# A change to a kernel

A Trainium2 kernel in raw Bass. Each change is traced through the code before it is run; then its result is given, and at the end why.

## The inputs

From the reference program:

~~~python
D_MODEL = 1024
BATCH = 1
SEQ = 1024
DEPTH = 1
DEC_BATCH = 8
DEC_SEQ = 8
PAST_LEN = 1024
PAGE_SIZE = 128
C_CONV = D_MODEL // 2
HEAD_DIM = 64
N_HEADS = D_MODEL // (2 * HEAD_DIM)
N_KV_HEADS = N_HEADS // 2
GROUP = N_HEADS // N_KV_HEADS
N_IDX_HEADS = 16
IDX_DIM = 64
TOPK_MAX = 256
Q_BLOCK = 128
CONV_WIDTH = 31
ROPE_THETA = 500000.0
ROPE_FRACTION = 4
D_MIX = C_CONV + N_HEADS * HEAD_DIM
D_FF = -(-(8 * D_MODEL) // (3 * 256)) * 256
IN_SPLIT_SIZES = (C_CONV, C_CONV, N_HEADS * HEAD_DIM, N_KV_HEADS * HEAD_DIM,
                  N_KV_HEADS * HEAD_DIM, N_IDX_HEADS * IDX_DIM, IDX_DIM)
D_IN = sum(IN_SPLIT_SIZES) + N_IDX_HEADS
kernel_name = 'hymba_conformer_dsa_decoder_step'
_drawn_inputs = setup_inputs
def setup_inputs(seed: int = 0) -> dict:
    key = jax.random.key(seed)
    ks = jax.random.split(key, 24)
    f32 = jnp.float32
    n_pages = PAST_LEN // PAGE_SIZE
    n_used = DEC_BATCH * n_pages
    n_pool = n_used + n_used // 4
    def nrm(k, shape, scale=1.0):
        return jax.random.normal(k, shape, f32) * scale
    page_table = jax.random.permutation(ks[0], n_pool)[:n_used].reshape(DEC_BATCH, n_pages).astype(jnp.int32)
    return {
        'x_prompt': nrm(ks[1], (BATCH, SEQ, D_MODEL)),
        'x_sample': nrm(ks[2], (DEC_BATCH, DEC_SEQ, D_MODEL)),
        'cache_k': nrm(ks[3], (DEPTH, n_pool, PAGE_SIZE, N_KV_HEADS, HEAD_DIM)),
        'cache_v': nrm(ks[4], (DEPTH, n_pool, PAGE_SIZE, N_KV_HEADS, HEAD_DIM)),
        'cache_idx_k': nrm(ks[5], (DEPTH, n_pool, PAGE_SIZE, IDX_DIM)),
        'state_conv': nrm(ks[6], (DEPTH, DEC_BATCH, CONV_WIDTH - 1, C_CONV), 0.5),
        'page_table': page_table,
        'attn_norm_g': 1.0 + nrm(ks[7], (DEPTH, D_MODEL), 0.1),
        'w_in': nrm(ks[8], (DEPTH, D_MODEL, D_IN), D_MODEL ** -0.5),
        'q_norm_g': 1.0 + nrm(ks[9], (DEPTH, HEAD_DIM), 0.1),
        'k_norm_g': 1.0 + nrm(ks[10], (DEPTH, HEAD_DIM), 0.1),
        'conv_dw_w': nrm(ks[11], (DEPTH, CONV_WIDTH, C_CONV), CONV_WIDTH ** -0.5),
        'conv_dw_b': nrm(ks[12], (DEPTH, C_CONV), 0.01),
        'conv_ln_g': 1.0 + nrm(ks[13], (DEPTH, C_CONV), 0.1),
        'conv_ln_b': nrm(ks[14], (DEPTH, C_CONV), 0.01),
        'w_out': nrm(ks[15], (DEPTH, D_MIX, D_MODEL), D_MIX ** -0.5),
        'ffn_norm_g': 1.0 + nrm(ks[16], (DEPTH, D_MODEL), 0.1),
        'w_gate': nrm(ks[17], (DEPTH, D_MODEL, D_FF), D_MODEL ** -0.5),
        'w_up': nrm(ks[18], (DEPTH, D_MODEL, D_FF), D_MODEL ** -0.5),
        'w_down': nrm(ks[19], (DEPTH, D_FF, D_MODEL), D_FF ** -0.5),
    }
def setup_inputs(seed=0):
    import zlib
    import numpy as np
    out = dict(_drawn_inputs(seed))
    spreads = {}
    factors = {'q_norm_g': 5.734, 'conv_dw_b': 6.399, 'conv_ln_b': 8.0}
    for name, (base, spread) in spreads.items():
        noise = np.random.default_rng([zlib.crc32(name.encode()), seed]).standard_normal(out[name].shape)
        drawn = base * np.exp(spread * noise) if base else spread * noise
        out[name] = __import__('jax').numpy.asarray(drawn.astype(out[name].dtype))
    for name, factor in factors.items():
        out[name] = (out[name] * factor).astype(out[name].dtype)
    return out
~~~

## The kernel

This version passes the check below. Parts that the changes do not touch are left out, as marked.

~~~python
from contextlib import ExitStack
import numpy as np
import concourse.bass as bass
from concourse import mybir
F32 = mybir.dt.float32
F32R = mybir.dt.float32r
BF16 = mybir.dt.bfloat16
I32 = mybir.dt.int32
ALU = mybir.AluOpType
ACT = mybir.ActivationFunctionType
AX_X = mybir.AxisListType.X
P = 128
D = 1024
S = 1024
NS, TS = 8, 8
PAST, PAGE = 1024, 128
NPG = PAST // PAGE
C = 512
NH, NKV, HD = 8, 4, 64
NI, ID = 16, 64
TOPK = 256
W = 31
F = 2816
KT = D // P
CT = C // P
SR = NS * TS
ROWS = S + SR
NT = S // P + 1
SAMPLE = NT - 1
SKEYS = PAST + TS
FIRST = TOPK // P
NSEL = S // P - FIRST
U_VAL, U_GATE, Q_AT, KV_AT = 0, C, 2 * C, 2 * C + NH * HD
QI_AT = KV_AT + 2 * NKV * HD
KI_AT = QI_AT + NI * ID
KIW = ID + NI
FAR = -2.0e38
TAKEN = -3.0e38
DROP = -1.0e30
RMS_EPS, LN_EPS = 1e-6, 1e-5
# ... lines 41 to 46 stand in the diff
CHUNKS = [ALL, SEL, SEL, ALL, ALL, ALL, ALL]
BASE = [sum(len(c) for c in CHUNKS[:i]) for i in range(8)]
# ... lines 49 to 56 stand in the diff
def cols_of(t):
    return slice(t * P, t * P + rows_of(t))
def acc_at(t):
# ... lines 60 to 64 left out
K_ID, K_TRI, K_COS, K_SIN = 0, P, 2 * P, 2 * P + NT * 16
# ... lines 66 to 68 left out
K_GQ = K_NEW + TS
K_GK = K_GQ + HD
K_CW = K_GK + HD
K_CB = K_CW + CT * W
# ... lines 73 to 76 left out
K_END = K_FEW + NSEL + 1
# ... lines 78 to 80 left out
    after = np.arange(P)[None, :] > np.arange(P)[:, None]
# ... lines 82 to 104 left out
def decoder_program(nc, A, O):
    ctx = ExitStack()
    with ctx:
        def sb(name, shape, dt=F32):
            return ctx.enter_context(nc.sbuf_tensor(name, shape, dt))
        def sem(name):
            return ctx.enter_context(nc.semaphore(name))
        hi_t = sb("hi_t", [P, KT, ROWS], F32R)
        lo_t = sb("lo_t", [P, KT, ROWS], F32R)
# ... lines 114 to 126 left out
        kin_t = sb("kin_t", [ID, SR])
# ... lines 128 to 135 left out
        s_hi = sb("s_hi", [P, NSEL + 1])
        s_w = sb("s_w", [P, HALVINGS, NSEL + 1])
        s_mid = sb("s_mid", [P, NSEL + 1])
        s_cnt = sb("s_cnt", [P, NSEL + 1])
        s_few = sb("s_few", [P, NSEL + 1])
        s_up = sb("s_up", [P, NSEL + 1])
        s_add = sb("s_add", [P, NSEL + 1])
        s_m8 = sb("s_m8", [P, NSEL + 1, 8])
        s_eq = sb("s_eq", [P, 2, NSEL + 1, 8])
        s_thr = sb("s_thr", [P, 2, NSEL + 1])
# ... lines 146 to 151 left out
        def at(name, off, shape, dt=F32):
            return nc.alloc_sbuf_tensor_at(name, shape, dt, offset=arena + off)
# ... lines 154 to 159 left out
        qi_tok = at("qi_tok", 0, [P, NSEL + 1, D])
        qi_t = at("qi_t", 28672, [P, 2, 8, P])
        ki_t = at("ki_t", 36864, [P, S])
        acc = at("acc", 40960, [P, acc_at(S // P)])
        sacc = at("sacc", 57856, [SR, SKEYS])
# ... lines 165 to 172 stand in the diff
        k_t = at("k_t", 20512, [P, 2, ROWS])
        qst = at("qst", 29760, [P, 3, NH * HD])
        hsq = at("hsq", 35904, [P, NH * HD])
        hsq_k = at("hsq_k", 20512, [P, NT, NKV * HD])
        rt_k = at("rt_k", 20512, [P, 2, NT * NKV * 16])
        left = at("left", 20512, [P, 2, SKEYS])
        k_tok = at("k_tok", 61984, [P, NT, NKV * HD])
        PU = W - 1
# ... lines 181 to 188 stand in the diff
        sm = at_w("sm", 12288, [P, 4, S])
        pt = at_w("pt", 28672, [P, 2, S])
        o_tok = at_w("o_tok", 36864, [P, NH * HD])
        ysq = at_w("ysq", 38912, [P, CT, 384])
        lnd = at_w("lnd", 45056, [P, 3, P])
        kt_b = [at("kt_b0", 29216, [P, 2, SKEYS]), at("kt_b1", 50944, [P, 2, SKEYS])]
        v_b = [at("v_b0", 37472, [P, NPG, NKV * HD]), at("v_b1", 59200, [P, NPG, NKV * HD])]
        p_s = at("p_s", 45664, [P, SKEYS])
        pt_s = at("pt_s", 67392, [P, NPG + 1, P])
        o_s = at("o_s", 72000, [P, NKV * HD])
        v_new = at("v_new", 0, [TS, NS, NKV * HD])
        q_blk = at("q_blk", 11296, [P, NS, 2, SR])
# ... lines 201 to 206 left out
        f_hi = at("f_hi", 36864, [P, 2, ROWS], F32R)
        f_lo = at("f_lo", 45568, [P, 2, ROWS], F32R)
# ... lines 209 to 212 left out
        ps = ctx.enter_context(nc.psum_tensor("ps", [P, 8, 512], F32))
        def wide(b, n, r=slice(0, P)):
            return ps[r, b:b + -(-n // 512), :].rearrange("p a b -> p (a b)")[:, 0:n]
# ... lines 216 to 228 left out
        split_lo = sem("split_lo")
        w_used = sem("w_used")
        proj_done = sem("proj_done")
        proj_evac = sem("proj_evac")
# ... lines 233 to 240 left out
        wall_ready = sem("wall_ready")
        qit_ps = sem("qit_ps")
        qit_ready = sem("qit_ready")
# ... lines 244 to 250 stand in the diff
        sidx_mm = sem("sidx_mm")
        srelu_done = sem("srelu_done")
        sw_mm = sem("sw_mm")
# ... lines 254 to 259 left out
        kt_ps = sem("kt_ps")
        kt_ready = sem("kt_ready")
        masks_ready = sem("masks_ready")
        u_mm = sem("u_mm")
        glu_sig = sem("glu_sig")
        glu_mul = sem("glu_mul")
# ... lines 266 to 272 left out
        ulast_ready = sem("ulast_ready")
        cst_ready = sem("cst_ready")
# ... lines 275 to 330 left out
        stores = sem("stores")
        fence_pool = sem("fence_pool")
        fence_dve = sem("fence_dve")
        ident = kf[:, K_ID:K_ID + P]
# ... lines 335 to 344 left out
        def _(sp):
# ... lines 346 to 359 left out
            def load_unit(n):
                if n >= RAW:
                    sp.wait_ge(split_lo, n - RAW + 1)
                dst = w_raw[:, n % RAW, :]
                if n < N_QI:
                    dst = dst[:, 0:KT * KIW].rearrange("p (k n) -> p k n", k=KT)
                elif N_U <= n < N_OUT:
                    dst = dst.rearrange("p (k n) -> p k n", k=KT)
# ... lines 368 to 385 left out
            for o in range(3, NT):
                load_x(o)
            sp.dma_start(O["conv_sample"][:, 0:PU - TS, :], A["state"][:, TS:PU, :]).then_inc(cst_out, 16)
# ... lines 389 to 405 stand in the diff
                sp.wait_ge(q_out[r], 48)
# ... lines 407 to 413 stand in the diff
                if i >= 2:
                    sp.wait_ge(qt_ps, i - 1)
                r = rows_of(i)
                sp.dma_start(q_ld[0:r, i % 2, :], q_scr[i, 0:r, :]).then_inc(q_in[i % 2], 16)
            def load_keys(b):
                if b >= 2:
                    sp.wait_ge(sqk_done, b // 2)
                for j in range(NPG):
                    pg = sp.value_load(pages[0:1, b * NPG + j:b * NPG + j + 1], min_val=0,
                                       max_val=ck.shape[0] - 1)
                    sp.dma_start(kt_b[b % 2][:, :, j * PAGE:(j + 1) * PAGE],
                                 ck[bass.ds(pg, 1)].rearrange("o (a p) s -> p (o a) s", a=2)
                                 ).then_inc(sk_in[b % 2], 16)
            def load_values(b):
                if b >= 2:
                    sp.wait_ge(spv_done, b - 1)
                for j in range(NPG):
                    pg = sp.value_load(pages[0:1, b * NPG + j:b * NPG + j + 1], min_val=0,
# ... lines 432 to 438 left out
            sp.wait_ge(mixc_lo, len(BLOCKS))
# ... lines 440 to 459 left out
            with sp.Fori(0, FG) as g:
                for j in range(6):
                    sp.wait_ge(split_lo, g * 6 + (N_FFN + j - RAW + 1))
# ... lines 463 to 469 left out
            for o in range(NT):
# ... lines 471 to 473 left out
                sp.dma_start(dst, x1[0:rows_of(t), t, :]).then_inc(stores, 16)
            sp.wait_ge(stores, 16 * (6 + NT))
        @block.gpsimd
        def _(pool):
# ... lines 478 to 482 left out
            def used(n):
                if n == 0:
                    return proj_done, BASE[1]
                if N_U <= n < N_OUT:
                    return u_mm, 3 * (n - N_U + 1)
                c, i = divmod(n - N_QI, 4) if n < N_U else divmod(n - N_OUT, 4)
                late = 0 if n < N_U else 4
                return (w_used, 3 * (c + late) + i + 1) if i < 3 else (proj_done, BASE[c + late + 2])
            def split(n):
                w = width(n)
                pool.wait_ge(raw_in[n % RAW], 16 * (n // RAW + 1))
                if n >= SLOTS:
                    pool.wait_ge(*used(n - SLOTS))
                pool.tensor_copy(w_hi[:, n % SLOTS, 0:w], w_raw[:, n % RAW, 0:w]).then_inc(split_hi, 1)
                pool.wait_ge(split_hi, n + 1)
                pool.tensor_tensor(w_lo[:, n % SLOTS, 0:w], w_raw[:, n % RAW, 0:w],
                                   w_hi[:, n % SLOTS, 0:w].bitcast(F32), ALU.subtract).then_inc(split_lo, 1)
# ... lines 500 to 511 left out
            def query_inverses(o):
                r = rows_of(ALL[o])
                pool.wait_ge(head_ms, o + 2)
                pool.tensor_tensor(hs[0:r, 2 + o % 2, :], hs[0:r, o % 2, :], half_neg[0:r, 0:NH], ALU.pow
# ... lines 516 to 531 stand in the diff
                pool.tensor_tensor(lnr[:, 3 * k:3 * k + 3], lnr[:, 3 * k:3 * k + 3], half_neg[:, 0:3],
                                   ALU.pow).then_inc(lnr_ready, 1)
            pool.wait_ge(mixc_lo, len(BLOCKS))
            pool.wait_ge(qblk_ready, 1)
            for n in range(25, 33):
                split(n)
            for o in range(NT):
                row_rs(NT + o, rows_of(ALL[o]), D)
            for j in range(6):
                split(N_FFN + j)
            with pool.Fori(0, FG - 1) as g:
                for j in range(6):
# ... lines 544 to 555 left out
                    pool.tensor_tensor(w_lo[:, slot, :], w_raw[:, raw, :], w_hi[:, slot, :].bitcast(F32),
                                       ALU.subtract).then_inc(split_lo, 1)
        @block.tensor
        def _(pe):
            def unit(n, k, width_):
                s = slice(k * width_, (k + 1) * width_)
                return w_hi[:, n % SLOTS, s], w_lo[:, n % SLOTS, s]
            def three(out, a_hi, a_lo, b_hi, b_lo, first, last):
                pe.matmul(out, a_hi, b_hi, start=first, stop=False)
                pe.matmul(out, a_hi, b_lo, start=False, stop=False)
                return pe.matmul(out, a_lo, b_hi, start=False, stop=last)
# ... lines 567 to 584 left out
            def project(c, n0, width_, evac):
# ... lines 586 to 589 left out
                for gi, group in enumerate(groups):
                    for t in group:
                        before = last_in_bank(c, t)
                        if before is not None:
                            pe.wait_ge(evac, before)
                    for k in range(KT):
                        n = n0 + k // per
                        if gi == 0 and k % per == 0:
                            pe.wait_ge(split_lo, n + 1)
# ... lines 599 to 615 left out
            pe.wait_ge(proj_evac, BASE[3])
# ... lines 617 to 620 left out
            pe.transpose(ps[0:NI, 5, SR:2 * SR], wi_tok[0:SR, SAMPLE, :], ident[0:SR, 0:SR]).then_inc(kit_ps, 1)
            pe.wait_ge(kit_ready, 6)
            pe.matmul(ps[:, 5, 0:SR], kf[0:NI, K_E:K_E + P], wts[:, :], start=True, stop=True).then_inc(wx_done, 1)
            pe.wait_ge(wall_ready, 1)
            def index_transposes(i):
                pe.wait_ge(qi_ready, 2 * (NSEL + 1))
# ... lines 627 to 631 left out
                mm.then_inc(qit_ps, 1)
            index_transposes(0)
            for i in range(NSEL):
                keys = (FIRST + i + 1) * P
                pe.wait_ge(qit_ready, 2 * i + 2)
                for h in range(NI):
                    n = i * NI + h
                    if n >= 3:
                        pe.wait_ge(relu_done, n - 2)
                    half = slice((h % 2) * ID, (h % 2 + 1) * ID)
# ... lines 642 to 646 left out
                    if h == 3 and i + 1 < NSEL:
                        index_transposes(i + 1)
            pe.wait_ge(qit_ready, 2 * NSEL)
            for h in range(NI):
                mm = pe.transpose(ps[0:ID, 6 + h // 8, (h % 8) * SR:(h % 8 + 1) * SR],
                                  qi_tok[0:SR, NSEL, h * ID:(h + 1) * ID], ident[0:SR, 0:SR])
# ... lines 653 to 655 left out
            KB = [(0, 512), (512, 1024), (1024, SKEYS)]
            def weigh(b):
                pe.wait_ge(srelu_done, b + 1)
                for j, (a, z) in enumerate(KB):
                    mm = pe.matmul(ps[0:SR, 3 + j, 0:z - a], w_all[:, b, :], rl[:, b % 2, a:z],
# ... lines 661 to 673 stand in the diff
            weigh(NS - 1)
# ... lines 675 to 681 stand in the diff
                    pe.transpose(ps[:, 2 * p + t // 4, (t % 4) * P:(t % 4 + 1) * P],
                                 k_tok[:, t, p * P:(p + 1) * P], ident)
            for p in range(2):
# ... lines 685 to 712 stand in the diff
            def query_transposes(i):
                pe.wait_ge(q_in[i % 2], 16 * (i // 2 + 1))
                if i > 1:
# ... lines 716 to 718 left out
                for j in range(4):
                    mm = pe.transpose(ps[:, 7, j * P:j * P + r], q_ld[0:r, i % 2, j * P:(j + 1) * P], ident[0:r, 0:r])
                mm.then_inc(qt_ps, 1)
            def head(h):
                g = h // 2
# ... lines 724 to 729 stand in the diff
                    pe.wait_ge(sm_done, n - 1)
                kh, pair, j = head(h)
                half = slice(kh * HD, (kh + 1) * HD)
                keys = (i + 1) * P
                for a in range(0, keys, 512):
                    w = min(512, keys - a)
                    mm = pe.matmul(ps[:, 2 * (n % 2) + a // 512, 0:w], q_t[half, i % 2, j, :],
                                   k_t[half, pair, a:a + w], start=True, stop=True)
                mm.then_inc(qk_done, 1)
            def turn(n):
# ... lines 740 to 745 left out
                for s in range(i + 1):
                    mm = pe.transpose(ps[:, 4 + s // 4, (s % 4) * P:(s % 4 + 1) * P],
                                      sm[:, n % 4, s * P:(s + 1) * P], ident)
# ... lines 749 to 760 left out
            def output_transposes(i):
                pe.wait_ge(o_ready, i + 1)
                pe.wait_ge(qt_ready, min(i + 2, S // P + 1))
                if sum(v < NH * (i + 1) + 3 for v in LN_AT) // 3 > 0:
                    pe.wait_ge(yn_ready, sum(v < NH * (i + 1) + 3 for v in LN_AT) // 3)
# ... lines 766 to 768 left out
            def layer_norm_sum(v):
                k = v // 3
                a, z = BLOCKS[k]
# ... lines 772 to 774 left out
                if v % 3 == 0:
                    pe.wait_ge(qt_ready, min(S // P + 1, (LN_AT[v] - 5) // NH + 2))
                    pe.wait_ge(mixa_hi, (LN_AT[v] - 3) // NH)
                    pe.wait_ge(mixa_lo, (LN_AT[v] - 3) // NH)
# ... lines 779 to 791 left out
                else:
                    pe.wait_ge(lnd_ready, k + 1)
                    for t in range(3 * k, 3 * k + 3):
                        r = rows_of(t)
                        mm = pe.matmul(ps[:, 7, t * P - a:t * P - a + r], ones[0:r, :], lnd[0:r, t % 3, 0:r],
# ... lines 797 to 812 stand in the diff
            output_transposes(S // P - 1)
            pe.wait_ge(mixa_hi, S // P)
            pe.wait_ge(mixa_lo, S // P)
            def sample_scores(pr):
                for par in range(2):
                    b = 2 * pr + par
                    pe.wait_ge(sk_in[par], 16 * NPG * (pr + 1))
# ... lines 820 to 825 left out
                    for j, (a, z) in enumerate(KB):
# ... lines 827 to 832 left out
            def turn_outputs(pr):
# ... lines 834 to 836 left out
                for p in range(2):
                    mm = pe.transpose(ps[:, 7, p * P:(p + 1) * P], o_s[:, p * P:(p + 1) * P], ident)
                mm.then_inc(sot_ps, 1)
            sample_scores(0)
            for pr in range(NS // 2):
# ... lines 842 to 853 left out
                for par in range(2):
                    b = 2 * pr + par
                    pe.wait_ge(sv_in[par], 16 * NPG * (pr + 1))
# ... lines 857 to 865 left out
            pe.wait_ge(sot_ready, NS // 2)
# ... lines 867 to 876 left out
            with pe.Fori(0, FG) as g:
                for c in range(2):
                    for gu in range(2):
                        n = N_FFN + 2 * c + gu
                        pe.wait_ge(split_lo, g * 6 + (n + 1))
# ... lines 882 to 891 left out
                pe.wait_ge(split_lo, g * 6 + (N_FFN + 6))
# ... lines 893 to 905 left out
        def _(act):
# ... lines 907 to 931 left out
            for o, t in enumerate(CHUNKS[0]):
                r = rows_of(t)
                act.wait_ge(proj_done, BASE[0] + o + 1)
                act.activation(kiw[0:r, t, :], ps[0:r, 4 if t == SAMPLE else t, 0:KIW], ACT.Copy
                               ).then_inc(proj_evac, 1)
            act.wait_ge(kiw_ready, 1)
            act.dma_start(O["ki_prompt"].rearrange("(t p) d -> p t d", p=P), kiw[:, 0:SAMPLE, 0:ID]).then_inc(stores, 16)
            act.dma_start(O["ki_sample"], kiw[0:SR, SAMPLE, 0:ID]).then_inc(stores, 16)
            for c in (1, 2):
                for o, t in enumerate(CHUNKS[c]):
                    r = rows_of(t)
                    act.wait_ge(proj_done, BASE[c] + o + 1)
                    act.activation(qi_tok[0:r, t - FIRST, (c - 1) * 512:c * 512],
                                   ps[0:r, 4 if t == SAMPLE else t, :], ACT.Copy).then_inc(proj_evac, 1)
            act.wait_ge(kit_ps, 1)
            for b in range(2):
                for half in range(2):
                    act.activation(ki_t[half * ID:(half + 1) * ID, b * 512:(b + 1) * 512], ps[0:ID, 6 + b, :],
                                   ACT.Copy).then_inc(kit_ready, 1)
            act.activation(kin_t[:, :], ps[0:ID, 5, 0:SR], ACT.Copy).then_inc(kit_ready, 1)
            act.activation(wts[:, :], ps[0:NI, 5, SR:2 * SR], ACT.Copy).then_inc(kit_ready, 1)
            def take_index_queries(i):
                act.wait_ge(qit_ps, i + 1)
                for b in range(2):
                    act.activation(qi_t[:, i % 2, 4 * b:4 * b + 4, :],
                                   ps[:, 6 + b, :].rearrange("p (j c) -> p j c", j=4), ACT.Copy
                                   ).then_inc(qit_ready, 1)
            take_index_queries(0)
            for i in range(NSEL):
                keys = (FIRST + i + 1) * P
                for h in range(NI):
                    n = i * NI + h
# ... lines 964 to 966 left out
                    act.activation(rl[:, n % 2, 0:keys], wide(2 * (n % 3), keys), ACT.Relu).then_inc(relu_done, 1)
                    if h == 8 and i + 1 < NSEL:
                        take_index_queries(i + 1)
            act.wait_ge(qist_ps, 1)
            for b in range(2):
                for hh in range(2):
                    ins = act.activation(
                        qis_t[:, :, 8 * b + 4 * hh:8 * b + 4 * hh + 4, :].rearrange("p b h t -> p h b t"),
                        ps[0:ID, 6 + b, hh * 256:(hh + 1) * 256].rearrange("p (h b t) -> p h b t", h=4, b=NS), ACT.Copy)
# ... lines 976 to 984 stand in the diff
                act.activation(rl[:, b % 2, :], wide(0, SKEYS), ACT.Relu).then_inc(srelu_done, 1)
            def take_keys_values(o):
# ... lines 987 to 989 left out
                act.wait_ge(proj_done, BASE[3] + o + 1)
                act.activation(v_tok[0:r, t, :], src[:, 256:512], ACT.Copy)
                act.activation(k_tok[0:r, t, :], src[:, 0:256], ACT.Copy).then_inc(proj_evac, 1)
# ... lines 993 to 1006 left out
            act.wait_ge(proj_evac, BASE[4])
            act.activation(hsq_k[:, 0:SAMPLE, :], k_tok[:, 0:SAMPLE, :], ACT.Square)
            act.activation(hsq_k[0:SR, SAMPLE, :], k_tok[0:SR, SAMPLE, :], ACT.Square).then_inc(head_sq, 1)
            for o in range(NT + 1):
                if o < NT:
# ... lines 1012 to 1014 left out
                    act.wait_ge(proj_done, BASE[4] + o + 1)
# ... lines 1016 to 1018 left out
                    for a in range(2):
                        ins = act.activation(
                            qs[:, a * 256:(a + 1) * 256].rearrange("p (r k d) -> p k r d", r=2, k=2),
                            src[:, a * 256:(a + 1) * 256].rearrange("p (k r d) -> p k r d", k=2, r=2), ACT.Copy)
# ... lines 1023 to 1025 left out
                    act.activation(hsq[0:r, :], qs, ACT.Square).then_inc(proj_evac, 1)
# ... lines 1027 to 1030 left out
                if o == 1:
                    act.wait_ge(k_ready, 1)
                    act.dma_start(O["k_prompt"].rearrange("(t p) d -> p t d", p=P), k_tok[:, 0:SAMPLE, :]).then_inc(stores, 16)
                    act.dma_start(O["k_sample"], k_tok[0:SR, SAMPLE, :]).then_inc(stores, 16)
                    act.dma_start(O["v_prompt"].rearrange("(t p) d -> p t d", p=P), v_tok[:, 0:SAMPLE, :]).then_inc(stores, 16)
# ... lines 1036 to 1047 stand in the diff
                    s = (2 * ct + 1) * 3 + j
                    act.wait_ge(u_mm, s + 1)
# ... lines 1050 to 1058 stand in the diff
            NA = NH * (S // P)
            def take_queries(i):
                act.wait_ge(qt_ps, i + 1)
                r = rows_of(i)
                act.activation(q_t[:, i % 2, :, 0:r], ps[:, 7, :].rearrange("p (j c) -> p j c", j=4)[:, :, 0:r],
                               ACT.Copy).then_inc(qt_ready, 1)
# ... lines 1065 to 1070 left out
            def take_weights(n):
# ... lines 1072 to 1075 left out
                act.activation(pt[:, n % 2, 0:min(keys, 512)], ps[:, 4, 0:min(keys, 512)], ACT.Copy
                               ).then_inc(pt_act, 1)
            def take_outputs(i):
                act.wait_ge(ot_ps, i + 1)
                act.activation(hi_t[:, CT:KT, cols_of(i)], ps[:, 7, :].rearrange("p (j c) -> p j c", j=4), ACT.Copy
                               ).then_inc(mixa_hi, 1)
            def layer_norm_step(v):
                k = v // 3
                a, z = BLOCKS[k]
# ... lines 1085 to 1089 left out
                elif v % 3 == 2:
                    act.wait_ge(yn_ready, k + 1)
                    for ct in range(CT):
                        ins = act.activation(y[:, ct, a:z], y[:, ct, a:z], ACT.Silu,
                                             bias=kf[:, K_LB + ct:K_LB + ct + 1], scale=kf[:, K_LG + ct:K_LG + ct + 1])
# ... lines 1095 to 1101 stand in the diff
                    exps(n)
                if n >= 2 and n - 2 < NA:
                    take_weights(n - 2)
                if n % NH == 6 and n < NA:
# ... lines 1106 to 1108 left out
                if n - 1 in LN_AT:
                    layer_norm_step(LN_AT.index(n - 1))
            take_outputs(S // P - 1)
            def take_sample_outputs(pr):
                act.wait_ge(sot_ps, pr + 1)
                act.activation(o_st[:, :, pr, :], ps[:, 7, 0:2 * P].rearrange("p (a c) -> p a c", a=2), ACT.Copy
                               ).then_inc(sot_ready, 1)
            for pr in range(NS // 2):
                for par in range(2):
                    b = 2 * pr + par
                    if b == 0:
                        act.wait_ge(mixc_lo, len(BLOCKS))
# ... lines 1121 to 1124 left out
                    act.activation(kt_b[par][:, :, PAST:SKEYS], k_t[:, :, S + b * TS:S + (b + 1) * TS], ACT.Copy
# ... lines 1126 to 1137 left out
                act.activation(pt_s[0:TS, NPG, :], ps[0:TS, 5, 0:P], ACT.Copy).then_inc(spt_ready, 1)
# ... lines 1139 to 1142 left out
            act.activation(hi_t[:, CT:KT, cols_of(SAMPLE)], mix_s[:, :, :], ACT.Copy).then_inc(mixs_hi, 1)
# ... lines 1144 to 1152 left out
            with act.Fori(0, FG) as g:
                for m in range(7):
# ... lines 1155 to 1159 left out
                    if m > 0:
# ... lines 1161 to 1165 left out
                        act.activation(f_hi[:, c, a:z], ff[:, (m - 1) % 2, 0:z - a], ACT.Copy).then_inc(f_hi_ready, 1)
        @block.vector
        def _(dve):
# ... lines 1169 to 1211 left out
            dve.wait_ge(proj_evac, NT)
# ... lines 1213 to 1219 left out
            for c in (1, 2):
                for o, t in enumerate(CHUNKS[c]):
                    r = rows_of(t)
                    dve.wait_ge(proj_evac, BASE[c] + o + 1)
                    if BASE[c] + o > NT:
                        dve.wait_ge(qi_ready, BASE[c] + o - NT)
# ... lines 1226 to 1248 left out
            dve.wait_ge(sw_mm, NS)
# ... lines 1250 to 1331 left out
            for o in range(NT):
# ... lines 1333 to 1335 left out
                dve.wait_ge(proj_evac, BASE[4] + o + 1)
# ... lines 1337 to 1373 left out
            with dve.If(again > 0):
                base = 0
                for k in range(NSEL + 1):
# ... lines 1377 to 1391 left out
            dve.sem_inc(masks_ready, 1)
            def conv_taps(first, last):
                for q in range(first, last):
# ... lines 1395 to 1400 stand in the diff
                    yp, ys = y[:, ct, 0:S], y[:, ct, S:ROWS].rearrange("p (b t) -> p b t", b=NS)
                    if j == 0:
                        bias = kf[:, K_CB + ct:K_CB + ct + 1]
                        dve.tensor_scalar(yp, up, w, bias, ALU.mult, ALU.add)
                        link(dve.tensor_scalar(ys, un, w, bias, ALU.mult, ALU.add))
                    elif j < W - 1:
                        dve.scalar_tensor_tensor(yp, up, w, yp, ALU.mult, ALU.add)
                        link(dve.scalar_tensor_tensor(ys, un, w, ys, ALU.mult, ALU.add))
# ... lines 1409 to 1416 stand in the diff
            for ct in range(CT):
                new = u[:, ct, PU + S:].rearrange("p (b w) -> p b w", b=NS)[:, :, PU:]
                for j, (a, z) in enumerate(BLOCKS):
                    n = 3 * ct + j
                    s = 2 * ct * 3 + j
                    dve.wait_ge(glu_sig, n + 1)
                    if z <= S:
                        ins = dve.tensor_tensor(u[:, ct, PU + a:PU + z], ps[:, s % 8, 0:z - a], sig[:, n % 2, 0:z - a],
                                                ALU.mult)
                    else:
                        dve.tensor_tensor(u[:, ct, PU + a:PU + S], ps[:, s % 8, 0:S - a], sig[:, n % 2, 0:S - a],
                                          ALU.mult)
                        ins = dve.tensor_tensor(new, ps[:, s % 8, S - a:z - a].rearrange("p (b t) -> p b t", b=NS),
                                                sig[:, n % 2, S - a:z - a].rearrange("p (b t) -> p b t", b=NS), ALU.mult)
                    ins.then_inc(glu_mul, 1)
                dve.wait_ge(glu_mul, 3 * ct + 3)
                dve.tensor_copy(u_last[:, ct, 0:PU], u[:, ct, S:S + PU])
                dve.tensor_copy(u_last[:, ct, PU:].rearrange("p (b t) -> p b t", b=NS), new).then_inc(ulast_ready, 1)
                if ct < CT - 1:
                    conv_taps(TAPS_BESIDE_U * ct, TAPS_BESIDE_U * (ct + 1))
            NA = NH * (S // P)
            def mask_scores(n):
# ... lines 1439 to 1443 left out
                if n == 0:
                    dve.wait_ge(u_mm, 3 * 2 * CT)
# ... lines 1446 to 1469 left out
            def lows(i):
                dve.wait_ge(mixa_hi, i + 1)
                dve.tensor_tensor(lo_t[:, CT:KT, cols_of(i)], ps[:, 7, :].rearrange("p (j c) -> p j c", j=4),
                                  hi_t[:, CT:KT, cols_of(i)].bitcast(F32), ALU.subtract).then_inc(mixa_lo, 1)
            def layer_norm_step(v):
                k = v // 3
                a, z = BLOCKS[k]
# ... lines 1477 to 1481 left out
                elif v % 3 == 1:
                    dve.wait_ge(var_mm, k + 1)
                    if k == len(BLOCKS) - 1:
# ... lines 1485 to 1490 left out
                    for t in range(3 * k, 3 * k + 3):
                        r = rows_of(t)
                        ins = dve.tensor_scalar(lnd[0:r, t % 3, 0:r], ident[0:r, 0:r], lnr[0:r, t:t + 1], float(C),
# ... lines 1494 to 1500 left out
            def conv_lows(k):
                a, z = BLOCKS[k]
                dve.wait_ge(mixc_hi, k + 1)
# ... lines 1504 to 1511 stand in the diff
                    take_weights(n - 2)
                if n < NA:
                    until = TAPS_BESIDE_U * (CT - 1) + -(-(CT * W - TAPS_BESIDE_U * (CT - 1)) * sum(weight[:n + 1])
                                                         // sum(weight))
# ... lines 1516 to 1521 left out
                if n - 1 in LN_AT:
                    layer_norm_step(LN_AT.index(n - 1))
                if n - 2 in LN_AT[2::3]:
                    conv_lows(LN_AT.index(n - 2) // 3)
            conv_lows(len(BLOCKS) - 1)
# ... lines 1527 to 1529 left out
            for h in range(NH):
                kh, pair, j = (h // 2) % 2, h // 4, (h // 4) * 2 + h % 2
                half = slice(kh * HD, (kh + 1) * HD)
                ins = dve.tensor_copy(q_blk[half, :, pair, h * TS:(h + 1) * TS],
                                      q_t[half, 0, j, 0:SR].rearrange("p (b t) -> p b t", b=NS))
            ins.then_inc(qblk_ready, 1)
            for pr in range(NS // 2):
                dve.wait_ge(sqk_done, pr + 1)
                link(dve.reduce_max(mx[:, 0:1], wide(0, SKEYS), AX_X))
# ... lines 1539 to 1545 left out
            dve.wait_ge(sot_ready, NS // 2)
# ... lines 1547 to 1553 left out
            dve.tensor_tensor(lo_t[:, CT:KT, cols_of(SAMPLE)], mix_s[:, :, :],
                              hi_t[:, CT:KT, cols_of(SAMPLE)].bitcast(F32), ALU.subtract).then_inc(mixs_lo, 1)
            dve.wait_ge(x1_in, 32)
            for n in range(2 * NT):
                t, c = ALL[n % NT], n // NT
                r = rows_of(t)
                dve.wait_ge(proj_done, BASE[5] + n + 1)
# ... lines 1561 to 1640 left out
~~~

## The check

Each version is built for the chip and then run in the instruction-level simulator with its race detector on. The run must end, and the outputs must be finite and agree with the reference within bounds. A version can fail by a data race, a semaphore race, a deadlock, NaN or inf, wrong values, a read of memory that it has not written, or a refusal by the build. The simulator fills memory that was never written with NaN and refuses most reads of bytes that still belong to an earlier tile. The race detector takes semaphore waits and drains, with what follows from them, as order. Queue order serves between TensorE's matmuls and transposes, except in the row-tile case below; on another engine it does not order a compute instruction's write after an earlier compute instruction's read, whatever the distance. It also counts as data races, when nothing orders them, two engines on one PSUM bank and 32-partition quadrant, reads included; two matmuls from different row tiles of one tiling mode into one bank and quadrant; and two Pool instructions in which different Q7 cores both read or both write the same 16 partitions, the cores being counted from each operand's start partition. A wait on an engine's compute instruction covers its earlier compute instructions. Most reads of SBUF or PSUM bytes last written under another tensor's name are refused, padding included.

## Change 1, to the kernel above

~~~diff
--- before.py
+++ after.py
@@ -41,6 +41,7 @@
 RAW, SLOTS = 2, 6
 N_KIW, N_QI, N_KV, N_Q, N_U, N_OUT, N_FFN = 0, 1, 9, 13, 17, 25, 33
 FG = F // P // 2
+AHEAD = 4
 BLOCKS = [(0, 384), (384, 768), (768, ROWS)]
 ALL = [SAMPLE] + list(range(S // P))
 SEL = [SAMPLE] + list(range(FIRST, S // P))
@@ -49,8 +50,8 @@
 COUNT_ACT = (2, 4, NSEL)
 COUNT_DVE = tuple(k for k in range(NSEL + 1) if k not in COUNT_ACT)
 HALVINGS = 11
-CONV_TILES = 6
-LN_AT = (48, 49, 50, 55, 56, 57, 63, 64, 65)
+CONV_HEADS = 45
+LN_AT = (46, 48, 50, 55, 57, 58, 63, 65, 66)
 TAPS_BESIDE_U = 14
 def rows_of(t):
     return SR if t == SAMPLE else P
@@ -165,8 +166,8 @@
         w_all = at("w_all", 57856, [P, NS, SR])
         rl = at("rl", 61984, [P, 2, SKEYS])
         kiw = at("kiw", 71200, [P, NT, KIW])
-        kis_t = [at(f"kis_t{i}", 4128 * i, [ID, SKEYS]) for i in range(2)]
-        qis_t = at("qis_t", 8256, [ID, NS, NI, TS])
+        kis_t = [at(f"kis_t{i}", 4128 * i, [ID, SKEYS]) for i in range(AHEAD)]
+        qis_t = at("qis_t", 4128 * AHEAD, [ID, NS, NI, TS])
         mneg = at("mneg", 0, [P, mask_at(S // P)], BF16)
         smneg = at("smneg", 9216, [SR, SKEYS], BF16)
         v_tok = at("v_tok", 11296, [P, NT, NKV * HD])
@@ -181,8 +182,8 @@
         UC = PU + S + NS * (PU + TS)
         u = at("u", 29216, [P, CT, UC])
         y = at("y", 50944, [P, CT, ROWS])
-        sig = at("sig", 64000, [P, 2, 384])
-        u_last = at("u_last", 68352, [P, CT, PU + SR])
+        sig = at("sig", 20512, [P, 2, 384])
+        u_last = at("u_last", 23584, [P, CT, PU + SR])
         cst = at("cst", 69856, [SR, 2, C])
         q_ld = at_w("q_ld", 4096, [P, 2, NH * HD])
         q_t = at_w("q_t", 8192, [P, 2, 4, P])
@@ -244,7 +245,7 @@
         idx_mm = sem("idx_mm")
         relu_done = sem("relu_done")
         acc_done = sem("acc_done")
-        kis_in = [sem(f"kis_in{i}") for i in range(2)]
+        kis_in = [sem(f"kis_in{i}") for i in range(AHEAD)]
         kin_done = sem("kin_done")
         qist_ps = sem("qist_ps")
         qist_ready = sem("qist_ready")
@@ -389,17 +390,18 @@
             for n in range(2, 17):
                 load_unit(n)
             sp.wait_ge(consts_in, 48)
-            sp.wait_ge(qit_ps, NSEL)
             for b in range(NS):
-                if b >= 2:
-                    sp.wait_ge(sidx_mm, b - 1)
+                if b < AHEAD:
+                    sp.wait_ge(qit_ps, b + 2)
+                else:
+                    sp.wait_ge(sidx_mm, b - AHEAD + 1)
                 for j in range(NPG):
                     pg = sp.value_load(pages[0:1, b * NPG + j:b * NPG + j + 1], min_val=0,
                                        max_val=ck.shape[0] - 1)
-                    sp.dma_start(kis_t[b % 2][:, j * PAGE:(j + 1) * PAGE],
+                    sp.dma_start(kis_t[b % AHEAD][:, j * PAGE:(j + 1) * PAGE],
                                  A["cache_it"][bass.ds(pg, 1)].rearrange("o d s -> d (o s)")
-                                 ).then_inc(kis_in[b % 2], 16)
-            for n in range(17, 19):
+                                 ).then_inc(kis_in[b % AHEAD], 16)
+            for n in range(17, 21):
                 load_unit(n)
             sp.wait_ge(masks_ready, 2 + FIRST)
             for r in range(3):
@@ -407,7 +409,7 @@
             for ct in range(CT):
                 dst = u[:, ct, PU + S:].rearrange("p (b w) -> p b w", b=NS)[:, :, 0:PU]
                 sp.dma_start(dst, A["state_t"][ct * P:(ct + 1) * P]).then_inc(u_state, 16)
-            for n in range(19, 27):
+            for n in range(21, 27):
                 load_unit(n)
             sp.wait_ge(u_mm, 3 * 4)
             for i in range(NT):
@@ -516,16 +518,18 @@
                                    ).then_inc(head_rs, 1)
             for o in range(NT):
                 row_rs(o, rows_of(ALL[o]), D)
-                if o % 3 == 1:
-                    split(o // 3)
-            for n in range(3, 17):
+                if o == 2:
+                    split(0)
+            for n in range(1, 17):
                 split(n)
             key_inverses()
             split(17)
             split(18)
             for o in range(NT):
                 query_inverses(o)
-            for n in range(19, 25):
+                if o in (4, 6):
+                    split(19 + (o - 4) // 2)
+            for n in range(21, 25):
                 split(n)
             for k in range(len(BLOCKS)):
                 pool.wait_ge(lnv_ready, k + 1)
@@ -661,13 +665,13 @@
                                    start=(b == 0), stop=(b == NS - 1))
                 mm.then_inc(sw_mm, 1)
             for b in range(NS):
-                pe.wait_ge(kis_in[b % 2], 16 * NPG * (b // 2 + 1))
+                pe.wait_ge(kis_in[b % AHEAD], 16 * NPG * (b // AHEAD + 1))
                 pe.wait_ge(kin_done, b + 1)
                 if b > 0:
                     pe.wait_ge(srelu_done, b)
                 for j, (a, z) in enumerate(KB):
                     mm = pe.matmul(ps[:, j, 0:z - a], qis_t[:, b, :, :].rearrange("p h t -> p (h t)"),
-                                   kis_t[b % 2][:, a:z], start=True, stop=True)
+                                   kis_t[b % AHEAD][:, a:z], start=True, stop=True)
                 mm.then_inc(sidx_mm, 1)
                 if b > 0:
                     weigh(b - 1)
@@ -675,7 +679,25 @@
             pe.wait_ge(masks_ready, 1)
             project(3, N_KV, 512, proj_evac)
             project(4, N_Q, 512, proj_evac)
-            pe.wait_ge(proj_evac, BASE[5])
+            for ct in range(CT):
+                for g in range(2):
+                    n = N_U + 2 * ct + g
+                    pe.wait_ge(split_lo, n + 1)
+                    for j, (a, z) in enumerate(BLOCKS):
+                        s = (2 * ct + g) * 3 + j
+                        if s < 8:
+                            pe.wait_ge(proj_evac, BASE[4] + s + 2)
+                        if s >= 8:
+                            before = s - 8
+                            c2, g2, j2 = before // 6, before // 3 % 2, before % 3
+                            pe.wait_ge(glu_sig if g2 else glu_mul, 3 * c2 + j2 + 1)
+                        for k in range(KT):
+                            w = unit(n, k, P)
+                            mm = three(ps[:, s % 8, 0:z - a], *w, hi_t[:, k, a:z], lo_t[:, k, a:z],
+                                       k == 0, k == KT - 1)
+                        mm.then_inc(u_mm, 1)
+            pe.wait_ge(glu_mul, 3 * CT)
+            pe.wait_ge(glu_sig, 3 * CT)
             pe.wait_ge(k_ready, 1)
             for t in range(S // P):
                 for p in range(2):
@@ -685,28 +707,10 @@
                 mm = pe.transpose(ps[:, 4, p * SR:(p + 1) * SR], k_tok[0:SR, SAMPLE, p * P:(p + 1) * P],
                                   ident[0:SR, 0:SR])
             mm.then_inc(kt_ps, 1)
-            pe.wait_ge(kt_ready, 3)
+            pe.wait_ge(ulast_ready, CT)
             for ct in range(CT):
-                for g in range(2):
-                    n = N_U + 2 * ct + g
-                    pe.wait_ge(split_lo, n + 1)
-                    for j, (a, z) in enumerate(BLOCKS):
-                        s = (2 * ct + g) * 3 + j
-                        if s >= 8:
-                            before = s - 8
-                            c2, g2, j2 = before // 6, before // 3 % 2, before % 3
-                            pe.wait_ge(glu_sig if g2 else glu_mul, 3 * c2 + j2 + 1)
-                        for k in range(KT):
-                            w = unit(n, k, P)
-                            mm = three(ps[:, s % 8, 0:z - a], *w, hi_t[:, k, a:z], lo_t[:, k, a:z],
-                                       k == 0, k == KT - 1)
-                        mm.then_inc(u_mm, 1)
-            pe.wait_ge(ulast_ready, CT)
-            pe.wait_ge(glu_mul, 3 * CT)
-            pe.wait_ge(glu_sig, 3 * CT)
-            for ct in range(CT):
-                pe.transpose(ps[0:PU, 0, ct * P:(ct + 1) * P], u_last[:, ct, 0:PU], ident)
-                mm = pe.transpose(ps[0:SR, 1, ct * P:(ct + 1) * P], u_last[:, ct, PU:], ident)
+                pe.transpose(ps[0:PU, 5, ct * P:(ct + 1) * P], u_last[:, ct, 0:PU], ident)
+                mm = pe.transpose(ps[0:SR, 6, ct * P:(ct + 1) * P], u_last[:, ct, PU:], ident)
             mm.then_inc(ut_ps, 1)
             pe.wait_ge(cst_ready, 2)
             NA = NH * (S // P)
@@ -724,6 +728,8 @@
                 return g % 2, g // 2, (g // 2) * 2 + h % 2
             def scores(n):
                 i, h = divmod(n, NH)
+                if n == 0:
+                    pe.wait_ge(kt_ready, 3)
                 if h == 0:
                     pe.wait_ge(qt_ready, i + 1)
                 if n >= 2:
@@ -797,16 +803,16 @@
                                        start=True, stop=True)
                     mm.then_inc(lnb_mm, 1)
             query_transposes(0)
-            for n in range(NA + 3):
+            for n in range(NA + 4):
                 if n < NA:
                     scores(n)
                 if n >= 2 and n - 2 < NA:
                     turn(n - 2)
-                if n >= 3:
+                if n >= 3 and n - 3 < NA:
                     values(n - 3)
                 if n % NH == 5 and n < NA:
                     query_transposes(n // NH + 1)
-                if n % NH == 3 and n > NH:
+                if n % NH == 3 and NH < n < NA:
                     output_transposes(n // NH - 1)
                 if n in LN_AT:
                     layer_norm_sum(LN_AT.index(n))
@@ -976,9 +982,9 @@
                 ins.then_inc(qist_ready, 1)
             act.wait_ge(acc_done, nsteps)
             for b in range(NS):
-                if b >= 2:
-                    act.wait_ge(sidx_mm, b - 1)
-                act.activation(kis_t[b % 2][:, PAST:SKEYS], kin_t[:, b * TS:(b + 1) * TS], ACT.Copy).then_inc(kin_done, 1)
+                if b >= AHEAD:
+                    act.wait_ge(sidx_mm, b - AHEAD + 1)
+                act.activation(kis_t[b % AHEAD][:, PAST:SKEYS], kin_t[:, b * TS:(b + 1) * TS], ACT.Copy).then_inc(kin_done, 1)
                 act.wait_ge(sidx_mm, b + 1)
                 if b >= 2:
                     act.wait_ge(sw_mm, b - 1)
@@ -1036,12 +1042,6 @@
                     act.dma_start(O["v_sample"].rearrange("b t c -> (b t) c"), v_tok[0:SR, SAMPLE, :]).then_inc(stores, 16)
             act.wait_ge(bad_ready, 1)
             act.dma_start(s_row[0:1, 0:P], s_bad[:, :]).then_inc(flag_in, 16)
-            act.wait_ge(kt_ps, 1)
-            for p in range(2):
-                act.activation(k_t[:, p, 0:S], wide(2 * p, S), ACT.Copy).then_inc(kt_ready, 1)
-            act.activation(k_t[:, :, S:ROWS], ps[:, 4, 0:2 * SR].rearrange("p (a c) -> p a c", a=2), ACT.Copy
-                           ).then_inc(kt_ready, 1)
-            act.wait_ge(stores, 16 * 6)
             for ct in range(CT):
                 for j, (a, z) in enumerate(BLOCKS):
                     n = 3 * ct + j
@@ -1050,9 +1050,15 @@
                     if n >= 2:
                         act.wait_ge(glu_mul, n - 1)
                     act.activation(sig[:, n % 2, 0:z - a], ps[:, s % 8, 0:z - a], ACT.Sigmoid).then_inc(glu_sig, 1)
+            act.wait_ge(kt_ps, 1)
             act.wait_ge(ut_ps, 1)
-            act.activation(cst[0:PU, 0, :], ps[0:PU, 0, :], ACT.Copy).then_inc(cst_ready, 1)
-            act.activation(cst[:, 1, :], ps[0:SR, 1, :], ACT.Copy).then_inc(cst_ready, 1)
+            for p in range(2):
+                act.activation(k_t[:, p, 0:S], wide(2 * p, S), ACT.Copy).then_inc(kt_ready, 1)
+            act.activation(k_t[:, :, S:ROWS], ps[:, 4, 0:2 * SR].rearrange("p (a c) -> p a c", a=2), ACT.Copy
+                           ).then_inc(kt_ready, 1)
+            act.wait_ge(stores, 16 * 6)
+            act.activation(cst[0:PU, 0, :], ps[0:PU, 5, :], ACT.Copy).then_inc(cst_ready, 1)
+            act.activation(cst[:, 1, :], ps[0:SR, 6, :], ACT.Copy).then_inc(cst_ready, 1)
             act.wait_ge(cst_ready, 2)
             act.dma_start(O["conv_prompt"], cst[0:PU, 0, :]).then_inc(cst_out, 16)
             act.dma_start(O["conv_sample"][:, PU - TS:PU, :], cst[:, 1, :]).then_inc(cst_out, 16)
@@ -1095,7 +1101,7 @@
                     link(ins)
                     act.activation(hi_t[:, 0:CT, a:z], y[:, :, a:z], ACT.Copy).then_inc(mixc_hi, 1)
             take_queries(0)
-            for n in range(NA + 3):
+            for n in range(NA + 4):
                 if n < NA:
                     if n % NH == 0 and n >= 2 * NH:
                         act.wait_ge(o_ready, n // NH - 1)
@@ -1395,6 +1401,9 @@
                     ct, j = divmod(q, W)
                     if q == 0:
                         dve.wait_ge(u_state, 16 * CT)
+                    if q == 2 * W:
+                        dve.wait_ge(kt_ps, 1)
+                        dve.wait_ge(stores, 16 * 6)
                     w = kf[:, K_CW + q:K_CW + q + 1]
                     up = u[:, ct, j:j + S]
                     un = u[:, ct, PU + S:].rearrange("p (b w) -> p b w", b=NS)[:, :, j:j + TS]
@@ -1409,8 +1418,6 @@
                     else:
                         dve.scalar_tensor_tensor(yp, up, w, yp, ALU.mult, ALU.add).then_inc(conv_done, 1)
                         dve.scalar_tensor_tensor(ys, un, w, ys, ALU.mult, ALU.add).then_inc(conv_done, 1)
-            dve.wait_ge(kt_ready, 3)
-            dve.wait_ge(stores, 16 * 6)
             for r in range(3):
                 dve.wait_ge(q_out[r], 48)
             dve.memset(u[:, :, 0:PU], 0.0)
@@ -1504,8 +1511,8 @@
                 dve.tensor_tensor(lo_t[:, 0:CT, a:z], y[:, :, a:z], hi_t[:, 0:CT, a:z].bitcast(F32), ALU.subtract
                                   ).then_inc(mixc_lo, 1)
             taken = TAPS_BESIDE_U * (CT - 1)
-            weight = [n // NH + 1 if n < NH * CONV_TILES else 0 for n in range(NA)]
-            for n in range(NA + 3):
+            weight = [n // NH + 1 if n < CONV_HEADS else 0 for n in range(NA)]
+            for n in range(NA + 4):
                 if n < NA:
                     mask_scores(n)
                 if n >= 2 and n - 2 < NA:
~~~

### Trace

1. Hunks in order.
   - Constants: `AHEAD = 4`; `CONV_TILES` becomes `CONV_HEADS = 45`; new `LN_AT`.
   - Layout: four `kis_t`, `qis_t` moved to 16512, `sig` to 20512, `u_last` to 23584.
   - `kis_in` grows to four semaphores.
   - SP: index-key loads start on `qit_ps` b+2; units 19 and 20 load earlier.
   - Pool: splits 0 to 2 move, 19 and 20 go inside the query loop.
   - PE: `kis_t` indexing; the U projection precedes the key transposes; `u_last` goes to banks 5 and 6; the `kt_ready` wait moves into `scores(0)`; the head loop gains a trip.
   - ACT: `kin` copies, sigmoid loop before the `k_t` copies, longer loop.
   - DVE: waits move to tap 2*W, `kt_ready` wait removed, new weights, longer loop.

2. Early `kis_t` loads. `qi_tok` slot i is bytes 4096i to 4096(i+1). `kis_t[b]` is 4128b to 4128(b+1), so b=0 touches slots 0 and 1, and b=3 (12384 to 16512) touches slots 3 and 4. `sp.wait_ge(qit_ps, b + 2)` gives transposes 0..b+1: 2 for b=0, 5 for b=3. Slot b+1 is therefore always read first. `qi_ready` at 14 precedes those transposes, so the in-place writes of `qi_tok` are over too. Closed.

3. Reuse. b=4 waits `sidx_mm` 1, b=7 waits 4, and ACT has the same test. PE expects 16*8*(b//4+1): 128 for b=0..3, 256 for b=4..7. The second batch on one semaphore starts only after PE has consumed the first, so no two batches mix. ACT writes columns 1024 to 1031, which the DMA does not touch.

4. `qis_t` at 16512 is 4096 bytes, ending at 20608, inside slots 4 and 5. ACT writes it after `qist_ps`, which PE raises behind all index transposes; the sample slot begins at 24576. The next owners are `v_tok` (11296 to 20512) and `hsq_k`/`rt_k`/`left` (from 20512). ACT writes `v_tok` after chunk 3's `proj_done`, behind every `sidx` matmul, and `hsq_k` later still. The writes of `left` are left out; DVE's printed `wait_ge(sw_mm, NS)` covers the `sidx` matmuls for what follows it.

5. Splits. Does split(19) stall Pool for ever? `used(13)` is divmod(12,4) = (3,0), `w_used` 10: unit 13's last use in chunk 4. It stands after `query_inverses(4)`, whose tile is t=3. The second half of chunk 4 needs bank 4, which the sample tile shares, and that tile's evacuation is the first. The grouping itself is left out. `BASE[4] + s + 2` agrees with bank t for tile t. split(20) needs `w_used` 11 after tile t=5. The loads: unit 19 needs `split_lo` 18, unit 20 needs 19, both reached by split(18), which precedes the query loop. No printed line closes a cycle. Moving splits 1 and 2 after the row loop delays only chunk 1, since chunk 0 uses unit 0 alone.

6. U projection before all evacuations. s=0 writes bank 0 after `proj_evac` BASE[4]+2, tile t=0 (o=1). s=4 waits BASE[4]+6, which covers both users of bank 4. s=7 waits BASE[4]+9. The increment sits on the Square after the PSUM copies, and a wait on it covers the earlier copies. For s=8, before=0 gives `glu_mul` 1; for s=23, before=15 is c2=2, g2=1, j2=0, so `glu_sig` 7. Closed.

7. `sig` is 20512 to 23584, `u_last` 23584 to 25088, both inside `k_t` (20512 to 29216). Could ACT write `sig` while `rt_k` or `hsq_k` is still read? ACT has waited `k_ready` at o==1, and DVE's key work precedes it. For `left`, the old code wrote `k_t` over the same bytes with only `bad_ready` and key waits, not `masks_ready`; the uses of `left` are left out, and no printed line shows a live read then. `u_last` is written by DVE after `glu_sig`, which follows ACT's `k_ready` wait, so DVE's earlier `rt_k` reads are ordered through ACT.

8. `k_t` over `sig` and `u_last`. ACT waits `kt_ps` and `ut_ps`. PE raised `kt_ps` after `glu_mul` 12, so every read of `sig` is over; `ut_ps` follows the transposes of `u_last`. Closed by those two waits.

9. PSUM after U. Key transposes use banks 0 to 4 after both `glu` counts are 12. The `u_last` transposes fill 4*128 = 512 columns of banks 5 and 6. ACT reads those and raises `cst_ready`, for which PE waits before `query_transposes(0)`. `scores(0)` writes bank 0 after `kt_ready` 3; bank 4 comes later in PE order. Bank 7 was last read as s=23 by the sigmoid. No two engines share a bank.

10. DVE's lost waits. `u` is 29216 to 50944, clear of `k_t`. `y` for ct 0 and 1 ends at 59648, below `k_tok` at 61984. ct 2 (59648 to 64000) and ct 3 reach `k_tok`. The first tap of ct 2 is q=62, exactly 2*W, where `kt_ps` and `stores` 96 are awaited. Taps beside U are 42, so this falls in the head loop. The removed chain also ordered DVE's old reads before the `memset`; `q_out` still follows DVE's query work, later than `k_ready`. `cst` (69856 on) overlaps `k_tok`; ACT waits `kt_ps` and `stores` before writing it.

11. Progress. PE at s=8 needs DVE, which needs `q_out` and, for taps, `u_state`; SP issues that after unit 20 and `masks_ready`. None of these waits on `kt_ps`, and DVE's own `kt_ps` wait comes after all of `glu_mul`. No cycle. `q_ld` still follows `u_mm` 12, i.e. units 17 to 20.

12. Taps: the weights are 8*(1+2+3+4+5) + 5*6 = 150, complete at n=44, where `until` is 42+82 = 124 = 4*31. The norm starts at 46.

13. Norm and bank 7. Query transposes stand at 45, 53, 61; output transposes at 51, 59 and after the loop. At 46: `qt_ready` (41//8)+2 = 7, `mixa` 43//8 = 5; both are issued earlier. At 55: 8 and 6. At 63: 9 and 7. Groups 46 to 50, 55 to 58, 63 to 66 contain no other bank 7 user. Outputs at 51, 59 and the tail wait `yn_ready` 1, 2, 3 (LN_AT below 51, 59, 67). PE's step at 58 needs `lnd_ready` from DVE's trip 58, whose scores and turn PE has already issued. 66 is alike.

14. Extra trip n=67. `layer_norm_step` for 66 runs at n-1=66. `conv_lows` runs at 52 and 60, and the third follows the loop. PE guards `values` and `output_transposes` (67%8 = 3). ACT's printed branches are guarded. Left-out lines 1106 to 1108 and 1516 to 1521 could hold an unguarded branch; they are not guessed at.

15. The riskiest access is `sig` and `u_last` inside the key bytes, closed by ACT's `k_ready` and `bad_ready` waits before and `kt_ps` with `ut_ps` after. No fault follows from the printed lines; the residue is the hidden head-loop branches at n=67. The forecast is a pass.

Verdict before the run: it passes the check (chance of passing: 77 in 100).

### Result

The version passed the check.

## Why change 1 passed

A near version deadlocked:

~~~text
DeadlockException: Deadlock detected!
simulate(): machine quiescent with 7 timeline(s) still parked — deadlock:
  Core 0: DVE waits for PL, PL waits for SP, SP waits for DVE.
  The program has branches, so an instruction said to be still to come may never run.
  Core 0: DVE is stuck at I-10118 (TensorTensor, kernel.py:1352): head_rs (Sem145) is 6 and must be >= 7. PL I-3160 (TensorTensor, kernel.py:517) would add 1, but comes 3 instructions after I-3155, where PL is stuck; 3 more instructions would add to it.
[cut]
~~~

From that version to this one:

~~~diff
--- before.py
+++ after.py
@@ -402,5 +402,5 @@
                                  A["cache_it"][bass.ds(pg, 1)].rearrange("o d s -> d (o s)")
                                  ).then_inc(kis_in[b % AHEAD], 16)
-            for n in range(17, 19):
+            for n in range(17, 21):
                 load_unit(n)
             sp.wait_ge(masks_ready, 2 + FIRST)
@@ -410,5 +410,5 @@
                 dst = u[:, ct, PU + S:].rearrange("p (b w) -> p b w", b=NS)[:, :, 0:PU]
                 sp.dma_start(dst, A["state_t"][ct * P:(ct + 1) * P]).then_inc(u_state, 16)
-            for n in range(19, 27):
+            for n in range(21, 27):
                 load_unit(n)
             sp.wait_ge(u_mm, 3 * 4)
~~~

The place most easily broken is `split(19 + (o - 4) // 2)`, now inside Pool's query loop. Pool blocks in order, so `split(19)` after `query_inverses(4)` holds back `query_inverses(5)` until unit 19 is in `w_raw`. The line that keeps this right is SP's `for n in range(17, 21):`, which stands before `sp.wait_ge(masks_ready, 2 + FIRST)`. The loads of units 19 and 20 wait only for `split_lo` 18 and 19, given by `split(17)` and `split(18)`, ahead of the query loop.

In the near version that range ended at 19, and unit 19 was issued after the `masks_ready` and `q_out` waits. Its run shows the cycle: DVE has `head_rs` 6 and needs 7. Five query inverses (o = 0 to 4), and likely one count from `key_inverses()`, make 6. The one awaited plus "3 more" are the four left, o = 5 to 8, so Pool stands between o = 4 and o = 5, at `split(19)`. "PL waits for SP" is then likely the `raw_in` wait, and "SP waits for DVE" likely `masks_ready` or `q_out`; the message names neither semaphore. The rule comes from the code and the message: a load needed by an engine must not be queued behind a wait which that engine's later work feeds.

On a chip. No chip run of this version is shown, and a pass in the simulator leaves that open.

The trace in hindsight. The forecast was right. Step 5 decided it: it asked whether `split(19)` stalls Pool and found that unit 19 needs `split_lo` 18 and unit 20 needs 19, both given before the query loop. It did not say there that the loads must precede SP's `masks_ready` wait; step 11 only touches that order, and step 15 ranked `sig` and `u_last` as riskier.

Step 7 is too broad in "not `masks_ready`": PE passed `pe.wait_ge(masks_ready, 1)` before the key transposes, so the first count did stand ahead of `kt_ps`; no printed line puts the count after the `If` there.

Steps 7 and 14 rested in part on left-out lines. The pass settles step 14's doubt about n = 67. It settles only the path executed; whether the `If` was entered is not printed.

To carry over. When a blocking weight split is moved earlier into an engine's loop, check that the DMA queue issues its load before any wait that depends on that loop's later trips.
